# A change to a kernel

A Trainium2 kernel in Tile. Each change is traced through the code before it is run; then its result is given, and at the end why.

## The inputs

From the reference program:

~~~python
D_MODEL = 2048
BATCH = 1
SEQ = 256
DEPTH = 1
N_MEM = 256
MIX_W = D_MODEL // 2
GLA_HEADS = 4
GLA_DV = MIX_W // GLA_HEADS
GLA_DK = GLA_DV // 2
GLA_RANK = 16
GLA_TAU = 16.0
GLA_CHUNK = 64
SB_HEADS = 8
SB_DH = MIX_W // SB_HEADS
SB_BLOCK = 128
MEM_HEADS = 4
MEM_DH = MIX_W // MEM_HEADS
N_BRANCH = 3
D_FF = int(math.ceil(8 * D_MODEL / 3 / 256) * 256)
EPS = 1e-6
SPLIT_SIZES = [
    GLA_HEADS * GLA_DK,
    GLA_HEADS * GLA_DK,
    GLA_HEADS * GLA_DV,
    GLA_HEADS * GLA_DV,
    GLA_RANK,
    SB_HEADS * SB_DH,
    SB_HEADS * SB_DH,
    SB_HEADS * SB_DH,
    MEM_HEADS * MEM_DH,
    N_BRANCH * D_MODEL,
]
IN_W = int(sum(SPLIT_SIZES))
SPLIT_POINTS = [int(p) for p in np.cumsum(SPLIT_SIZES)[:-1]]
kernel_name = "hybrid_gla_stickbreaking_memxattn_gated"
_drawn_inputs = setup_inputs
def setup_inputs(seed: int = 0) -> dict:
    key = jax.random.key(seed)
    ks = jax.random.split(key, 24)
    L, D = DEPTH, D_MODEL
    def w(k, shape, fan_in):
        return jax.random.normal(k, shape, jnp.float32) * (fan_in ** -0.5)
    def gain(k, shape):
        return 1.0 + 0.02 * jax.random.normal(k, shape, jnp.float32)
    return {
        "x": jax.random.normal(ks[0], (BATCH, SEQ, D), jnp.float32),
        "mem": jax.random.normal(ks[1], (BATCH, N_MEM, D), jnp.float32),
        "attn_norm": gain(ks[2], (L, D)),
        "w_in": w(ks[3], (L, D, IN_W), D),
        "gla_w_a2": w(ks[4], (L, GLA_RANK, GLA_HEADS * GLA_DK), GLA_RANK),
        "gla_b_a": 0.1 * jax.random.normal(ks[5], (L, GLA_HEADS * GLA_DK), jnp.float32),
        "gla_out_norm": gain(ks[6], (L, GLA_DV)),
        "w_br_gla": w(ks[7], (L, GLA_HEADS * GLA_DV, D), GLA_HEADS * GLA_DV),
        "sb_q_norm": gain(ks[8], (L, SB_DH)),
        "sb_k_norm": gain(ks[9], (L, SB_DH)),
        "w_br_sb": w(ks[10], (L, SB_HEADS * SB_DH, D), SB_HEADS * SB_DH),
        "mem_norm": gain(ks[11], (L, D)),
        "w_mem_kv": w(ks[12], (L, D, 2 * MEM_HEADS * MEM_DH), D),
        "mem_q_norm": gain(ks[13], (L, MEM_DH)),
        "mem_k_norm": gain(ks[14], (L, MEM_DH)),
        "w_br_mem": w(ks[15], (L, MEM_HEADS * MEM_DH, D), MEM_HEADS * MEM_DH),
        "w_o": w(ks[16], (L, D, D), D),
        "ffn_norm": gain(ks[17], (L, D)),
        "w_gate_up": w(ks[18], (L, D, 2 * D_FF), D),
        "w_down": w(ks[19], (L, D_FF, D), D_FF),
    }
def setup_inputs(seed=0):
    import zlib
    import numpy as np
    out = dict(_drawn_inputs(seed))
    spreads = {}
    factors = {'attn_norm': 3.408,
     'gla_b_a': 4.056,
     'gla_out_norm': 8.0,
     'sb_q_norm': 29.378,
     'sb_k_norm': 25.3,
     'mem_norm': 8.0,
     'mem_q_norm': 8.0,
     'mem_k_norm': 8.0,
     'ffn_norm': 12.112}
    for name, (base, spread) in spreads.items():
        noise = np.random.default_rng([zlib.crc32(name.encode()), seed]).standard_normal(out[name].shape)
        drawn = base * np.exp(spread * noise) if base else spread * noise
        out[name] = __import__('jax').numpy.asarray(drawn.astype(out[name].dtype))
    for name, factor in factors.items():
        out[name] = (out[name] * factor).astype(out[name].dtype)
    return out
~~~

## The kernel

This version passes the check below.

~~~python
from contextlib import ExitStack
import numpy as np
import concourse.bass as bass
import concourse.tile as tile
from concourse import mybir
from concourse._compat import with_exitstack
F32 = mybir.dt.float32
F32R = mybir.dt.float32r
I32 = mybir.dt.int32
AF = mybir.ActivationFunctionType
ALU = mybir.AluOpType
AX = mybir.AxisListType
P = 128
T = 256
D = 2048
KD = D // P
NB = 512
KG = 4
MIX = 1024
GH, GDK, GDV, GR, GC = 4, 128, 256, 16, 64
SH, SD = 8, 128
MH, MD = 4, 256
FF = 5632
EPS = 1e-6
TAU = 16.0
SP = KG
PAD = 96
A_GA = 3072
O_GQ, O_GK, O_GV, O_GR, O_SQ = 0, 512, 1024, 2048, 3072
O_SK, O_SV, O_MQ, O_G = O_SQ + MIX, O_SQ + 2 * MIX, O_SQ + 3 * MIX, O_SQ + 4 * MIX
VECS = {
    "mem_norm": 16,
    "attn_norm": 16,
    "ffn_norm": 16,
    "mem_k_norm": 2,
    "mem_q_norm": 2,
    "gla_out_norm": 2,
    "sb_q_norm": 1,
    "sb_k_norm": 1,
}
C_ID, C_STRICT, C_CAUSAL = 0, P, 2 * P
C_R = 3 * P
R_LATER, R_ONES, R_TRI, R_REST, R_IND = (P * i for i in range(5))
R_W = R_IND + 2
C_W = C_R + R_W
def constants():
    i, j = np.arange(P)[:, None], np.arange(P)[None, :]
    same = (i // GC) == (j // GC)
    blocks = [
        i == j,
        i < j,
        (i <= j) & same,
        i > j,
        np.ones((P, P), bool),
        (i <= j) & same,
        (i > j) & same,
        (i // GC) == np.arange(P // GC)[None, :],
    ]
    scale = [1, 1, 1, 1, 1, 1 / TAU, 1 / TAU, 1 / TAU]
    return np.concatenate([b.astype(np.float32) * np.float32(s) for b, s in zip(blocks, scale)], 1)
@with_exitstack
def trunk(ctx: ExitStack, tc: tile.TileContext, a, out):
    nc = tc.nc
    PS = bass.MemoryType.PSUM
    dve, act, pe = nc.vector, nc.scalar, nc.tensor
    const = ctx.enter_context(tc.tile_pool(name="const", bufs=1))
    IT = 2 * NB
    dram = ctx.enter_context(tc.tile_pool(name="dram", bufs=1, space=bass.MemoryType.DRAM))
    free_raw, splits, turn = [], [], [0]
    def widen(name, raw, w):
        pool = ctx.enter_context(tc.tile_pool(name=name, bufs=1, side="right", reuse_waits="tile"))
        free_raw.extend([(pool, raw)] * raw)
        splits.extend([(pool, w)] * w)
    pad = ctx.enter_context(tc.tile_pool(name="pad", bufs=1, side="right"))
    pad.tile([P, PAD], F32, name="pad")
    widen("ring1", 3, 4)
    small = ctx.enter_context(tc.tile_pool(name="small", bufs=2))
    main = ctx.enter_context(tc.tile_pool(name="main", bufs=1))
    xpool = ctx.enter_context(tc.tile_pool(name="xpool", bufs=1))
    ps = ctx.enter_context(tc.tile_pool(name="ps", bufs=4, space=PS))
    def acc():
        return ps.tile([P, NB], F32, tag="acc", name="acc", bufs=4)
    def tmp():
        return ps.tile([P, NB], F32, tag="tmp", name="tmp", bufs=4)
    background = []
    def step():
        while background:
            try:
                return next(background[0])
            except StopIteration:
                background.pop(0)
    def flush():
        while background:
            step()
    def pipelined(stages, n, gap):
        for r in range(n + gap * (len(stages) - 1)):
            for i in reversed(range(len(stages))):
                j = r - gap * i
                if 0 <= j < n:
                    stages[i](j)
                    yield
    def split(hi, lo, src, scale=None):
        if scale is None:
            act.copy(hi, src)
            dve.tensor_tensor(lo, src, hi.bitcast(F32), op=ALU.subtract)
        else:
            act.activation(hi, src, AF.Copy, scale=scale)
            dve.scalar_tensor_tensor(lo, src, scale, hi.bitcast(F32), op0=ALU.mult, op1=ALU.subtract)
    def rsqrt_mean(ss, n, width):
        m = small.tile([P, width], F32, name="rs_m", bufs=4)
        dve.tensor_scalar(m[:], ss, 1.0 / n, EPS, op0=ALU.mult, op1=ALU.add)
        h = small.tile([P, width], I32, name="rs_h", bufs=4)
        dve.tensor_scalar(h[:], m[:].bitcast(I32), 1, None, op0=ALU.logical_shift_right)
        yi = small.tile([P, width], I32, name="rs_i", bufs=4)
        dve.tensor_scalar(yi[:], h[:], float(0x5F3759DF), -1.0, op0=ALU.subtract, op1=ALU.mult)
        y = yi[:].bitcast(F32)
        for k in range(4):
            t = small.tile([P, width], F32, name="rs_t", bufs=4)
            dve.scalar_tensor_tensor(t[:], y, -0.5, y, op0=ALU.mult, op1=ALU.mult)
            dve.tensor_tensor(t[:], t[:], m[:], op=ALU.mult)
            yn = small.tile([P, width], F32, name=f"rs_y{k}", bufs=4)
            dve.scalar_tensor_tensor(yn[:], t[:], 1.5, y, op0=ALU.add, op1=ALU.mult)
            y = yn[:]
        return y
    def loads():
        slot = free_raw.pop(0)
        buf = slot[0].tile([P, KG, NB], F32, tag="raw", name="raw", bufs=slot[1])
        return buf, lambda: free_raw.append(slot)
    def parts():
        turn[0] += 1
        pool, n = splits[turn[0] % len(splits)]
        return [pool.tile([P, IT], F32R, tag=f"w{x}", name=f"w{x}", bufs=n) for x in "hl"]
    def piece():
        return kit.tile([P, NB], F32, tag="cv", name="cv", bufs=8)
    def gemm(xs, w, c0, row0=0, first=(), load=nc.sync.dma_start):
        o = [acc() for _ in range(2)]
        nk = len(xs)
        sizes = list(first)
        sizes += [min(KG, nk - k) for k in range(sum(sizes), nk, KG)]
        k0 = 0
        for n in sizes:
            xp = [x() if callable(x) else x for x in xs[k0 : k0 + n]]
            raw, done = loads()
            r0 = row0 + k0
            load(raw[:, :n], w[c0 // NB, :, r0 : r0 + n])
            for g in range(0, n, 2):
                m = min(2, n - g)
                wh, wl = (x[:].rearrange("p (k n) -> p k n", k=2) for x in parts())
                split(wh[:, :m], wl[:, :m], raw[:, g : g + m])
                if g + m == n:
                    done()
                for t in range(2):
                    s = slice(t * P, (t + 1) * P)
                    for j in range(m):
                        xh, xl = xp[g + j]
                        k = k0 + g + j
                        pe.matmul(o[t][:], xh[:, s], wh[:, j], start=k == 0, stop=False)
                        pe.matmul(o[t][:], xh[:, s], wl[:, j], start=False, stop=False)
                        pe.matmul(o[t][:], xl[:, s], wh[:, j], start=False, stop=k == nk - 1)
                step()
            k0 += n
        return o
    def sgemm(xs, forms, w, blks, p, row0=0, late=False):
        nk = len(xs)
        o = {(t, j): acc() for t in range(2) for j in range(2)}
        x0, x1 = tmp(), tmp()
        c, q, loaded, begun = {}, {}, {}, set()
        def load(j, k):
            raw, done = loads()
            n = min(KG, nk - k)
            nc.sync.dma_start(raw[:, :n], w[blks[j], :, row0 + k : row0 + k + n])
            return raw, done
        def mm(dst, xp, wh, wl, last):
            xh, xl = xp
            pe.matmul(dst[:], xh, wh, start=id(dst) not in begun, stop=False, skip_group_check=True)
            begun.add(id(dst))
            pe.matmul(dst[:], xh, wl, start=False, stop=False, skip_group_check=True)
            pe.matmul(dst[:], xl, wh, start=False, stop=last, skip_group_check=True)
        def half(raw, g):
            wh, wl = (x[:].rearrange("p (k n) -> p k n", k=2) for x in parts())
            split(wh, wl, raw[:, g : g + 2])
            return wh, wl
        def prod(dst, left, b, last, *sums):
            for g in range(0, p, 2):
                for to, of in sums:
                    x, y = (q[i][0][:, g : g + 2] for i in (to, of))
                    dve.tensor_tensor(x, x, y, op=ALU.add)
                wh, wl = half(q[b][0], g)
                for i in range(2):
                    mm(dst, left[g + i], wh[:, i], wl[:, i], last and g + i == p - 1)
                step()
        def single(h, t):
            return [[x[:, t * P : (t + 1) * P] for x in xs[h * SP + i]] for i in range(SP)]
        def formed(f):
            return [[x[:, f, i] for x in forms] for i in range(SP)]
        def put(at, *src):
            if late or at[0]:
                c[at] = piece()
                dst = c[at][:]
            else:
                dst = o[at][:]
                begun.add(id(o[at]))
            if len(src) == 1:
                act.copy(dst, src[0][:])
            else:
                dve.tensor_tensor(dst, src[0][:], src[1][:], op=ALU.subtract)
        def fetch(i, j, k):
            q[i] = load(j, k)
            loaded.update({(j, k + g): (q[i][0], g, None) for g in range(p, SP, 2)})
        def p1():
            fetch(21, 0, SP)
            prod(x0, single(1, 0), 21, False)
            put((0, 0), x0)
        def p2(last):
            fetch(11, 0, 0)
            prod(o[0, 0], single(0, 0), 11, last)
        def p3(last):
            if 12 not in q:
                fetch(12, 1, 0)
            prod(o[0, 1], formed(0), 12, last)
        def q4(last):
            prod(o[1, 0], single(0, 1), 11, last, (11, 21))
        def p5():
            fetch(22, 1, SP)
            prod(x1, formed(1), 21, True, (21, 22))
            c["p5"] = piece()
            act.copy(c["p5"][:], x1[:])
        def p6():
            if 12 not in q:
                fetch(12, 1, 0)
            nc.gpsimd.dma_start(q[22][0][:, :p], q[12][0][:, :p], accum_op=ALU.add)
            prod(x0, formed(2), 21, False, (21, 12))
            put((0, 1), c["p5"], x0)
        def p7():
            prod(x0, formed(3), 22, True)
            put((1, 0), x0)
            put((1, 1), c["p5"], x0)
        def rest(j, k, last):
            if (j, k) not in loaded:
                raw, done = load(j, k)
                loaded.update({(j, k + g): (raw, g, done if g or k + 2 == nk else None) for g in (0, 2)})
            raw, g, done = loaded[j, k]
            wh, wl = half(raw, g)
            if done:
                done()
            for t in range(2):
                for i in range(2):
                    xp = [x[:, t * P : (t + 1) * P] for x in xs[k + i]]
                    mm(o[t, j], xp, wh[:, i], wl[:, i], (t, j) in last and i == 1)
            step()
        r0, r1 = ([(rest, j, k) for k in range(2 * SP, nk, 2)] for j in range(2))
        l21, l22, l11, l12 = (
            [(rest, j, k + g) for g in range(p, SP, 2)] for j, k in ((0, SP), (1, SP), (0, 0), (1, 0))
        )
        a, b, e, f, g, h, i = ((x,) for x in (p1, p2, p3, q4, p5, p6, p7))
        if late:
            seq = [a, *l21, b, *l11, *r0, *r1[:1], (flush,), g, *l22, *r1[1:2], h, e, *l12, *r1[2:3], i, f, *r1[3:]]
        elif p == SP:
            seq = [a, g, *r0[:2], h, *r0[2:], e, *r1[:2], i, b, *r1[2:3], f, *r1[3:]]
        else:
            seq = [a, *l21, g, *r0[:2], h, *r0[2:], e, *l12, *r1[:1], i, *l22, b, *l11, *r1[1:3], f, *r1[3:]]
        uses = {21: [a, g, h, f, *l21], 22: [g, h, i, *l22], 11: [b, f, *l11], 12: [h, e, *l12]}
        into = {p2: [(0, 0)], p3: [(0, 1)], q4: [(1, 0)]}
        todo = [into.get(x[0], [(t, x[1]) for t in range(2)] if len(x) > 1 else []) for x in seq]
        gone = []
        for n, (what, *args) in enumerate(seq):
            left = {at for later in todo[n + 1 :] for at in later}
            last = [at for at in todo[n] if at not in left]
            what(*args, *([last] if args else [bool(last)] if what in into else []))
            for x, by in uses.items():
                if (what, *args) in by and not any(y in by for y in seq[n + 1 :]):
                    q[x][1]()
            for j in range(2):
                if j not in gone and (p7,) not in seq[n + 1 :] and not {(0, j), (1, j)} & left:
                    gone.append(j)
                    def result(t, j=j):
                        if (t, j) in c:
                            dve.tensor_tensor(c[t, j][:], o[t, j][:], c[t, j][:], op=ALU.add)
                            return c[t, j][:]
                        return o[t, j][:]
                    yield j, result
    def make_forms(parts, place):
        def add(dst, a, b, op=ALU.add):
            dve.tensor_tensor(dst, a, b, op=op)
        def make():
            a = {}
            for k in range(2):
                for i in range(2):
                    at = piece()
                    a[i, k] = at[:].rearrange("p (k t) -> p k t", k=SP)
                    n = 0
                    for h, l in parts:
                        m = h.shape[1]
                        lo, hi = max(k * SP, n), min((k + 1) * SP, n + m)
                        if lo < hi:
                            add(
                                a[i, k][:, lo - k * SP : hi - k * SP],
                                *(x[:, lo - n : hi - n, i * P : (i + 1) * P].bitcast(F32) for x in (h, l)),
                            )
                        n += m
                yield
            a11, a12, a21, a22 = a[0, 0], a[0, 1], a[1, 0], a[1, 1]
            add(a21, a22, a21, ALU.subtract)
            add(a22, a12, a22, ALU.subtract)
            add(a12, a21, a12, ALU.subtract)
            add(a11, a11, a12)
            yield
            for f, s in enumerate((a11, a21, a12, a22)):
                split(place[0][:, f], place[1][:, f], s)
                if f % 2:
                    yield
        background.append(make())
        return place
    def transpose(dst, src):
        pe.transpose(dst, src, ident)
    def load_T(tiles, src, gain, stage):
        have, at = set(), []
        for h, l in tiles:
            at += [(h[:, k], l[:, k]) for k in range(h.shape[1])]
        def chunk(k):
            if k not in have:
                g, G = (k, 1) if k < 2 else (k // 2 * 2, 2)
                have.update(range(g, g + G))
                r = stage.tile([P, 2, T], F32, name="xraw", tag="xraw", bufs=6)
                (nc.scalar if g == 0 and src is a["memT"] else nc.sync).dma_start(
                    r[:, :G], src[g * P : (g + G) * P, :].rearrange("(g p) t -> p g t", p=P)
                )
                if g == 0 and src is a["memT"]:
                    first()
                for j in range(G):
                    split(*at[g + j], r[:, j], gain[:, g + j : g + j + 1])
            return at[k]
        return [lambda k=k: chunk(k) for k in range(KD)]
    def token_rstd(name, src, r, n):
        ss = const.tile([P, 2], F32, name=f"{name}_ss")
        for t in range(2):
            raw, done = loads()
            x = raw[:].rearrange("p g n -> p (g n)")
            nc.sync.dma_start(x, src[t * P : (t + 1) * P, :])
            act.activation(x, x, AF.Square, accum_out=ss[:, t : t + 1])
            done()
            yield
        y = rsqrt_mean(ss[:], D, 2)
        dve.tensor_copy(r[:], y)
        dve.tensor_scalar(n[:], y, -1.0, None, op0=ALU.mult)
    def evac(dst, o, rstd):
        for t in range(2):
            act.activation(dst[:, t], o[t][:], AF.Copy, scale=rstd[:, t : t + 1])
    def project(dst, xs, w, c0, rstd):
        for n in range(0, MIX, NB):
            evac(dst[:, :, n : n + NB], gemm(xs, w, c0 + n), rstd)
    def normed_T(dst, src, heads, dim, gain, scratch):
        ss = small.tile([P, 2, heads], F32, name="hn_ss")
        for t in range(2):
            for n in range(0, MIX, NB):
                sq = scratch()
                act.activation(sq[:], src[:, t, n : n + NB], AF.Square)
                dve.tensor_reduce(
                    ss[:, t, n // dim : (n + NB) // dim],
                    sq[:].rearrange("p (h d) -> p h d", d=dim),
                    axis=AX.X,
                    op=ALU.add,
                )
            yield
        y = rsqrt_mean(ss[:].rearrange("p t h -> p (t h)"), dim, 2 * heads)
        for t in range(2):
            v = src[:, t].rearrange("p (h d) -> p h d", h=heads)
            dve.tensor_tensor(
                v, v, y[:, t * heads : (t + 1) * heads].unsqueeze(2).to_broadcast([P, heads, dim]), op=ALU.mult
            )
            yield
        yield
        e = dim // P
        for c in range(0, 8, 2 * e):
            for q in range(e):
                p = tmp()
                for i in range(2):
                    ch = c + q + i * e
                    for t in range(2):
                        transpose(p[:, i * T + t * P : i * T + (t + 1) * P], src[:, t, ch * P : (ch + 1) * P])
                d = dst[:, c + q : c + q + e + 1 : e, :]
                dve.tensor_scalar(
                    d, p[:].rearrange("p (c t) -> p c t", c=2), gain[:, q : q + 1], None, op0=ALU.mult
                )
                yield
    w_in, w_kv = a["w_in"], a["w_mem_kv"]
    vecs = const.tile([P, sum(VECS.values())], F32, name="vecs")
    def first():
        nc.scalar.dma_start(vecs[:], a["vecs"])
        act.preload_act_table_set("natural_log_exp_and_others")
    gain, i = {}, 0
    for n, cols in VECS.items():
        gain[n] = vecs[:, i : i + cols]
        i += cols
    g_mem, g_attn, g_ffn = gain["mem_norm"], gain["attn_norm"], gain["ffn_norm"]
    g_mk, g_mq, g_sk = gain["mem_k_norm"], gain["mem_q_norm"], gain["sb_k_norm"]
    g_gla = gain["gla_out_norm"]
    opool = tc.alloc_tile_pool(name="opool", bufs=2)
    sec = tc.alloc_tile_pool(name="sec", bufs=1)
    def section(name, tag):
        return sec.tile([P, 2, MIX], F32, tag=tag, name=name)
    def pair(name):
        t = main.tile([P, 2, 2, MIX], F32, tag="resid", name=name)
        return t[:, 0], t[:, 1]
    def chunks(t):
        return t.rearrange("p a b -> p (a b)").rearrange("p (c t) -> p c t", c=8)
    mk, mkT = section("mk", "a"), chunks(section("mkT", "b")[:])
    mv, mqT = pair("mv_mqT")
    mqT = chunks(mqT)
    mempool = tc.alloc_tile_pool(name="mempool", bufs=2)
    zeros = mempool.tile([P, NB], mybir.dt.bfloat16, name="zeros", bufs=1)
    dve.memset(zeros[:], 0.0)
    idle = tmp()
    for _ in range(8):
        pe.matmul(idle[:], zeros[:, :P], zeros[:], start=True, stop=True)
    def outT():
        return [opool.tile([P, 8, T], F32R, tag=f"o{x}", name=f"o{x}") for x in "hl"]
    mems = load_T([outT(), outT()], a["memT"], g_mem, mempool)
    cst = const.tile([P, C_R], F32, name="cst")
    cr = const.tile([P, R_W], F32R, name="cr")
    r_mem, nr_mem, r_x, nr_x = (const.tile([P, 2], F32, name=n) for n in ("r_mem", "nr_mem", "r_x", "nr_x"))
    def load_consts():
        raw, done = loads()
        r = raw[:].rearrange("p g n -> p (g n)")
        nc.sync.dma_start(r[:, :C_W], a["consts"])
        act.copy(cst[:], r[:, :C_R])
        act.copy(cr[:], r[:, C_R:C_W])
        done()
        yield
    o = gemm(mems, w_kv, 0, first=(1, 1, 2))
    ident = cst[:, C_ID : C_ID + P]
    strict = cst[:, C_STRICT : C_STRICT + P]
    causal = cst[:, C_CAUSAL : C_CAUSAL + P]
    xtiles = [xpool.tile([P, KD, T], F32R, name=f"xT{x}", tag=f"xT{x}") for x in "hl"]
    xs = load_T([xtiles], a["xT"], g_attn, mempool)
    ind = cr[:, R_IND : R_IND + 2]
    later, ones, tri, rest = (cr[:, i : i + P] for i in (R_LATER, R_ONES, R_TRI, R_REST))
    g_sqs = const.tile([P, 1], F32, name="g_sqs")
    dve.tensor_scalar(g_sqs[:], gain["sb_q_norm"], SD**-0.5, None, op0=ALU.mult)
    background += [token_rstd("mem", a["mem"], r_mem, nr_mem), load_consts()]
    o1 = gemm(mems, w_kv, NB)
    flush()
    evac(mk[:, :, :NB], o, r_mem)
    evac(mk[:, :, NB:], o1, r_mem)
    def load_x():
        for k in range(0, KD, 2):
            xs[k]()
            yield
    background.append(normed_T(mkT, mk, MH, MD, g_mk, lambda: mempool.tile([P, NB], F32, name="hn_sq", tag="hn")))
    background.append(load_x())
    background.append(token_rstd("x", a["x"], r_x, nr_x))
    project(mv, mems, w_kv, MIX, r_mem)
    flush()
    xs = [x() for x in xs]
    mempool.release()
    att = tc.alloc_tile_pool(name="att", bufs=2)
    def ring(tag, bufs, dtype=F32):
        return att.tile([P, NB], dtype, tag=tag, name=tag, bufs=bufs)
    def ra():
        return ring("ra", 4)
    def rb():
        return ring("rb", 2)
    def rc():
        return ring("rc", 2, F32R)
    def rd():
        return ring("rd", 2, F32R)
    o_mem = outT()
    m_pr, m_prT = {}, {}
    def m_scores(h):
        s = tmp()
        sv = s[:].rearrange("p (t m) -> p t m", t=2)
        for t in range(2):
            for e in range(2):
                c = 2 * h + e
                pe.matmul(sv[:, t], mqT[:, c, t * P : (t + 1) * P], mkT[:, c, :], start=e == 0, stop=e == 1)
        mx = small.tile([P, 2], F32, name="mx")
        dve.tensor_reduce(mx[:], sv, axis=AX.X, op=ALU.max)
        dve.tensor_scalar(mx[:], mx[:], -(MD**-0.5), None, op0=ALU.mult)
        m_pr[h] = pr = ra()[:].rearrange("p (a b) -> p a b", a=2)
        sm = small.tile([P, 2], F32, name="sm")
        for t in range(2):
            act.activation(
                pr[:, t], sv[:, t], AF.Exp, bias=mx[:, t : t + 1], scale=MD**-0.5, accum_out=sm[:, t : t + 1]
            )
        dve.reciprocal(sm[:], sm[:])
        for t in range(2):
            dve.tensor_scalar(pr[:, t], pr[:, t], sm[:, t : t + 1], None, op0=ALU.mult)
    def m_turn(h):
        pr = m_pr.pop(h)
        pt = tmp()
        for m in range(2):
            for t in range(2):
                transpose(pt[:, m * T + t * P : m * T + (t + 1) * P], pr[:, t, m * P : (m + 1) * P])
        m_prT[h] = prT = rb()[:].rearrange("p (a b) -> p a b", a=2)
        act.copy(prT.rearrange("p m t -> p (m t)"), pt[:])
    def m_out(h):
        prT = m_prT.pop(h)
        o = tmp()
        for e in range(2):
            for m in range(2):
                pe.matmul(
                    o[:, e * T : (e + 1) * T],
                    mv[:, m, h * MD + e * P : h * MD + (e + 1) * P],
                    prT[:, m],
                    start=m == 0,
                    stop=m == 1,
                )
        split(*(x[:, 2 * h : 2 * h + 2].rearrange("p c t -> p (c t)") for x in o_mem), o[:])
    mq = section("mq", "d")
    project(mq, xs, w_in, O_MQ, r_x)
    background.append(normed_T(mqT, mq, MH, MD, g_mq, ra))
    background.append(pipelined((m_scores, m_turn, m_out), MH, 1))
    sq = section("sq", "a")
    project(sq, xs, w_in, O_SQ, r_x)
    sk = section("sk", "d")
    sqT = None
    evac(sk[:, :, :NB], gemm(xs, w_in, O_SK), r_x)
    flush()
    skT, sv_ = pair("skT_sv")
    skT = chunks(skT)
    sqT = chunks(section("sqT", "b")[:])
    background.append(normed_T(sqT, sq, SH, SD, g_sqs, ra))
    evac(sk[:, :, NB:], gemm(xs, w_in, O_SK + NB), r_x)
    background.append(normed_T(skT, sk, SH, SD, g_sk, ra))
    project(sv_, xs, w_in, O_SV, r_x)
    o_sb = outT()
    W = 3 * P
    def diagonal(x):
        return x[:, :W].rearrange("p (b q) -> p b q", b=3)[:, 0:3:2, :]
    strict2 = strict.unsqueeze(1).to_broadcast([P, 2, P])
    s_l, s_n = {}, {}
    def s_scores(h):
        z = tmp()
        pe.matmul(z[:, 0:T], skT[:, h, 0:P], sqT[:, h, :], start=True, stop=True)
        pe.matmul(z[:, T:W], skT[:, h, P:T], sqT[:, h, P:T], start=True, stop=True)
        s_l[h] = ls = ra()
        act.activation(ls[:, :W], z[:, :W], AF.Abs)
        act.activation(ls[:, :W], ls[:, :W], AF.Exp, scale=-1.0)
        act.activation(ls[:, :W], ls[:, :W], AF.Ln, bias=1.0)
        nl = rb()
        dve.scalar_tensor_tensor(nl[:, :W], z[:, :W], 0.0, ls[:, :W], op0=ALU.max, op1=ALU.add)
        dve.scalar_tensor_tensor(ls[:, :W], z[:, :W], 0.0, ls[:, :W], op0=ALU.min, op1=ALU.subtract)
        dve.tensor_tensor(diagonal(nl), diagonal(nl), strict2, op=ALU.mult)
        s_n[h] = nh, nlo = rc(), rd()
        split(nh[:, :W], nlo[:, :W], nl[:, :W])
    def s_rest(h):
        ls = s_l[h]
        r = tmp()
        for i, n in enumerate(s_n.pop(h)):
            pe.matmul(r[:, :W], later, n[:, :W], start=i == 0, stop=False)
            pe.matmul(r[:, P:T], ones, n[:, T:W], start=False, stop=i == 1)
        dve.tensor_tensor(ls[:, :W], ls[:, :W], r[:, :W], op=ALU.subtract)
        act.activation(ls[:, :W], ls[:, :W], AF.Exp)
        dve.tensor_tensor(diagonal(ls), diagonal(ls), strict2, op=ALU.mult)
    def s_out(h):
        ls = s_l.pop(h)
        o = tmp()
        pe.matmul(o[:, 0:T], sv_[:, 0, h * SD : (h + 1) * SD], ls[:, 0:T], start=True, stop=False)
        pe.matmul(o[:, P:T], sv_[:, 1, h * SD : (h + 1) * SD], ls[:, T:W], start=False, stop=True)
        split(o_sb[0][:, h], o_sb[1][:, h], o[:, :T])
    flush()
    background.append(pipelined((s_scores, s_rest, s_out), SH, 1))
    gqk, gv = section("gqk", "a"), section("gv", "d")
    project(gqk, xs, w_in, O_GQ, r_x)
    project(gv, xs, w_in, O_GV, r_x)
    a2 = att.tile([GR, 512], F32, name="a2", bufs=1)
    nc.scalar.dma_start(a2[:], a["gla_w_a2"])
    ba = att.tile([P, 512], F32, name="ba", bufs=1)
    nc.scalar.dma_start(ba[:], a["gla_b_a"])
    raw, done = loads()
    raw = raw[:].rearrange("p g n -> p (g n)").rearrange("p (k n) -> p k n", k=KD)
    nc.sync.dma_start(raw, a["w_ga"])
    p = tmp()
    for k0 in range(0, KD, 8):
        hi, lo = (x[:].rearrange("p (k n) -> p k n", k=8) for x in parts())
        split(hi, lo, raw[:, k0 : k0 + 8])
        if k0 == 8:
            done()
        for j in range(8):
            xh, xl = xs[k0 + j]
            pe.matmul(p[:, :T], hi[:, j], xh, start=k0 + j == 0, stop=False)
            pe.matmul(p[:, :T], hi[:, j], xl, start=False, stop=False)
            pe.matmul(p[:, :T], lo[:, j], xh, start=False, stop=k0 + j == KD - 1)
    gaT = att.tile([GR, T], F32, name="gaT", bufs=1)
    dve.tensor_copy(gaT[:], p[:GR, :T])
    flush()
    def sigmoid(dst, o, t, table):
        if table:
            act.activation(dst, o, AF.Sigmoid, scale=r_x[:, t : t + 1])
        else:
            act.activation(dst, o, AF.Exp, scale=nr_x[:, t : t + 1])
            dve.tensor_scalar(dst, dst, 3e38, None, op0=ALU.min)
            act.activation(dst, dst, AF.Ln, bias=1.0)
            act.activation(dst, dst, AF.Exp, scale=-1.0)
    def gate():
        return att.tile([P, NB], F32, tag="sg", name="sg", bufs=2)[:]
    S = [att.tile([P, GDV], F32, name=f"S{h}", bufs=1) for h in range(GH)]
    o_gla, g_og = [], []
    causal4 = causal.bitcast(I32).unsqueeze(1).to_broadcast([P, GH, P])
    gr = section("gr", "b")
    def gla():
        for t in range(2):
            u = tmp()
            pe.matmul(u[:], gaT[:, t * P : (t + 1) * P], a2[:], start=True, stop=True)
            ls = ra()
            dve.scalar_tensor_tensor(ls[:], u[:], r_x[:, t : t + 1], ba[:], op0=ALU.mult, op1=ALU.add)
            e = rb()
            act.activation(e[:], ls[:], AF.Abs)
            act.activation(e[:], e[:], AF.Exp, scale=-1.0)
            act.activation(e[:], e[:], AF.Ln, bias=1.0)
            dve.scalar_tensor_tensor(ls[:], ls[:], 0.0, e[:], op0=ALU.min, op1=ALU.subtract)
            lh, ll = rc(), rd()
            split(lh[:], ll[:], ls[:])
            yield
            yield
            yield
            b, bl, dc = tmp(), tmp(), tmp()
            for dst, w in ((b, tri), (bl, rest)):
                pe.matmul(dst[:], w, lh[:], start=True, stop=False)
                pe.matmul(dst[:], w, ll[:], start=False, stop=True)
            for h in range(GH):
                for i, l in enumerate((lh, ll)):
                    pe.matmul(
                        dc[:, 2 * h : 2 * h + 2], l[:, h * GDK : (h + 1) * GDK], ind, start=i == 0, stop=i == 1
                    )
            qe, ke, kd = ra(), ra(), ra()
            act.activation(qe[:], b[:], AF.Exp)
            act.activation(ke[:], b[:], AF.Exp, scale=-1.0)
            act.activation(kd[:], bl[:], AF.Exp)
            dec = small.tile([P, 2 * GH], F32, name="g_dec")
            act.activation(dec[:], dc[:, : 2 * GH], AF.Exp)
            dve.scalar_tensor_tensor(qe[:], gqk[:, t, :512], GDK**-0.5, qe[:], op0=ALU.mult, op1=ALU.mult)
            dve.tensor_tensor(ke[:], gqk[:, t, 512:], ke[:], op=ALU.mult)
            dve.tensor_tensor(kd[:], gqk[:, t, 512:], kd[:], op=ALU.mult)
            yield
            yield
            turned = []
            for src in (qe, ke):
                p = tmp()
                for h in range(GH):
                    transpose(p[:, h * P : (h + 1) * P], src[:, h * GDK : (h + 1) * GDK])
                turned.append(rb()[:].rearrange("p (h t) -> p h t", h=GH))
                dve.tensor_copy(turned[-1].rearrange("p h t -> p (h t)"), p[:])
                yield
            qeT, keT = turned
            yield
            p = tmp()
            for h in range(GH):
                pe.matmul(p[:, h * P : (h + 1) * P], keT[:, h], qeT[:, h], start=True, stop=True)
            sT = ra()[:].rearrange("p (h t) -> p h t", h=GH)
            nc.gpsimd.memset(sT, 0.0)
            dve.copy_predicated(sT, causal4, p[:].rearrange("p (h t) -> p h t", h=GH))
            yield
            yield
            og = opool.tile([P, GH, GDV], F32, name="g_og", tag="g_og")
            ss = small.tile([P, GH], F32, name="g_ss")
            o = [tmp(), tmp()]
            ov = [o[h // 2][:, h % 2 * GDV : (h % 2 + 1) * GDV] for h in range(GH)]
            vh = [gv[:, t, h * GDV : (h + 1) * GDV] for h in range(GH)]
            for c in range(2):
                s = slice(c * GC, (c + 1) * GC)
                for h in range(GH):
                    if c == 0:
                        pe.matmul(ov[h], sT[:, h], vh[h], start=h % 2 == 0, stop=False, skip_group_check=True)
                    if (t, c) != (0, 0):
                        pe.matmul(ov[h][s], qeT[:, h, s], S[h][:], start=False, stop=c == 1, skip_group_check=True)
                if (t, c) != (1, 1):
                    d = [tmp(), tmp()]
                    for h in range(GH):
                        dh = d[h // 2][:, h % 2 * GDV : (h % 2 + 1) * GDV]
                        pe.matmul(dh, kd[s, h * GDK : (h + 1) * GDK], vh[h][s], start=True, stop=True)
                        if (t, c) == (0, 0):
                            dve.tensor_copy(S[h][:], dh)
                        else:
                            f = dec[:, 2 * h + c : 2 * h + c + 1]
                            dve.scalar_tensor_tensor(S[h][:], S[h][:], f, dh, op0=ALU.mult, op1=ALU.add)
                    yield
                    yield
            for h in range(GH):
                act.activation(og[:, h], ov[h], AF.Square, accum_out=ss[:, h : h + 1])
                dve.tensor_copy(og[:, h], ov[h])
            y = rsqrt_mean(ss[:], GDV, GH)
            yield
            dve.tensor_tensor(og[:], og[:], y.unsqueeze(2).to_broadcast([P, GH, GDV]), op=ALU.mult)
            yield
            ogf = og[:].rearrange("p h d -> p (h d)")
            dve.tensor_tensor(ogf, ogf, gr[:, t], op=ALU.mult)
            yield
            g_og.append(ogf)
    def gla_T():
        o_gla.extend(outT())
        for t, ogf in enumerate(g_og):
            for c in range(0, 8, 4):
                for e_ in range(2):
                    p = tmp()
                    for q in range(2):
                        ch = c + e_ + 2 * q
                        transpose(p[:, q * P : (q + 1) * P], ogf[:, ch * P : (ch + 1) * P])
                    split(
                        *(x[:, c + e_ : c + e_ + 3 : 2, t * P : (t + 1) * P] for x in o_gla),
                        p[:, :T].rearrange("p (c t) -> p c t", c=2),
                        g_gla[:, e_ : e_ + 1],
                    )
                    yield
    for n in range(0, MIX, NB):
        o = gemm(xs, w_in, O_GR + n)
        if n == 0:
            background.append(gla())
        for t in range(2):
            sg = gate()
            sigmoid(sg, o[t][:], t, False)
            v = gr[:, t, n : n + NB]
            act.activation(v, o[t][:], AF.Copy, scale=r_x[:, t : t + 1])
            dve.tensor_tensor(v, v, sg, op=ALU.mult)
    def to_chunks(src, n, hi, lo, gain):
        yield
        for c in range(0, 4, 2):
            p = tmp()
            for q in range(2):
                for t in range(2):
                    i = n + (c + q) * P
                    transpose(p[:, q * T + t * P : q * T + (t + 1) * P], src[t][:, i : i + P])
            if gain is None:
                split(*(x[:, c : c + 2].rearrange("p c t -> p (c t)") for x in (hi, lo)), p[:])
            else:
                for q in range(2):
                    i = n // P + c + q
                    split(hi[:, c + q], lo[:, c + q], p[:, q * T : (q + 1) * T], gain[:, i : i + 1])
            yield
    merged = main.tile([P, 2, D], F32, name="merged", tag="resid")
    def merge(g, y, n, first):
        for t in range(2):
            m = merged[:, t, n : n + NB]
            if first:
                dve.tensor_tensor(m, y[t][:], g[t], op=ALU.mult)
            else:
                dve.tensor_tensor(g[t], y[t][:], g[t], op=ALU.mult)
                dve.tensor_tensor(m, m, g[t], op=ALU.add)
    def pairs(t):
        return [(t[0][:, k], t[1][:, k]) for k in range(8)]
    xo = pairs(o_mem)
    for n in range(0, D, NB):
        g = gemm(xs, w_in, O_G + n)
        sg = [gate() for _ in range(2)]
        for t in range(2):
            sigmoid(sg[t], g[t][:], t, False)
        merge(sg, gemm(xo, a["w_br_mem"], n), n, True)
    flush()
    att.release()
    sec.release()
    widen("ring2", 2, 1)
    kit = mrg = tc.alloc_tile_pool(name="mrg", bufs=1, reuse_waits="tile")
    def form_tiles(name):
        return [kit.tile([P, 4, SP, P], F32R, name=f"{name}{x}", bufs=1) for x in "hl"]
    sx = make_forms([xtiles], form_tiles("sx"))
    background.append(gla_T())
    tm, later_on = [], []
    for b, w_br in ((1, "w_br_sb"), (0, "w_br_gla")):
        if b == 0:
            flush()
        xo = pairs((o_gla, o_sb)[b])
        for n0 in range(0, D, 2 * NB):
            gs = []
            k = (b * D + n0) // NB
            for _, result in sgemm(xs, sx, a["w_gate"], (k, k + 1), 4, late=b == 1 and n0 == 0):
                gs.append([piece()[:] for t in range(2)])
                for t in range(2):
                    act.activation(gs[-1][t], result(t), AF.Sigmoid, scale=r_x[:, t : t + 1])
            if b == 0 and n0 > 0:
                sm_ = make_forms(tm[:1], form_tiles("sx"))
            for n, g in zip((n0, n0 + NB), gs):
                merge(g, gemm(xo, a[w_br], n), n, False)
                if b == 0:
                    if n == n0:
                        tm.append(outT())
                    part = [x[:, n // NB % 2 * 4 : n // NB % 2 * 4 + 4] for x in tm[-1]]
                    (background if len(tm) == 1 else later_on).append(
                        to_chunks([merged[:, t] for t in range(2)], n, *part, None)
                    )
    background += later_on
    ms = pairs(tm[0]) + pairs(tm[1])
    hh = xpool.tile([P, KD, T], F32R, name="hh", tag="xTh")
    hl = xpool.tile([P, KD, T], F32R, name="hl", tag="xTl")
    x2 = None
    x2d = dram.tile([P, 2, D], F32, name="x2d")
    ss = small.tile([P, 2, 4], F32, name="x2_ss", bufs=1)
    for n0 in range(0, D, 2 * NB):
        xr = []
        for n in (n0, n0 + NB):
            xr.append(opool.tile([P, 2, NB], F32, name="xr", tag="g_og"))
            nc.sync.dma_start(xr[-1][:], a["x"][:, n : n + NB].rearrange("(t p) n -> p t n", p=P))
        for j, result in sgemm(ms, sm_, a["w_o"], (n0 // NB, n0 // NB + 1), 4, late=n0 == 0):
            if x2 is None:
                x2 = main.tile([P, 2, D], F32, name="x2", tag="resid")
            n = n0 + j * NB
            for t in range(2):
                v = x2[:, t, n : n + NB]
                dve.tensor_tensor(v, result(t), xr[j][:, t], op=ALU.add)
                act.activation(xr[j][:, t], v, AF.Square, accum_out=ss[:, t, n // NB : n // NB + 1])
                nc.gpsimd.dma_start(x2d[:, t, n : n + NB], v)
            k = n // P
            background.append(
                to_chunks([x2[:, t] for t in range(2)], n, hh[:, k : k + 4], hl[:, k : k + 4], g_ffn)
            )
    hs = [(hh[:, k], hl[:, k]) for k in range(KD)]
    s2 = small.tile([P, 2], F32, name="s2")
    dve.tensor_reduce(s2[:], ss[:], axis=AX.X, op=ALU.add)
    r2 = const.tile([P, 2], F32, name="r2")
    dve.tensor_copy(r2[:], rsqrt_mean(s2[:], D, 2))
    mrg.release()
    opool.release()
    kit = ctx.enter_context(tc.tile_pool(name="ffn", bufs=1, reuse_waits="tile"))
    widen("ring3", 0, 1)
    sf = make_forms([(hh, hl)], form_tiles("sf"))
    NF = FF // NB
    for part in (range(0, 4), range(4, 8), range(8, NF)):
        fs, tiles = [], []
        for i in part:
            for j, result in sgemm(hs, sf, a["w_gate_up"], (i, NF + i), 4, late=i == 0):
                if j == 0:
                    g = [piece()[:] for t in range(2)]
                    for t in range(2):
                        act.activation(g[t], result(t), AF.Silu, scale=r2[:, t : t + 1])
                    continue
                u = [piece()[:] for t in range(2)]
                for t in range(2):
                    dve.scalar_tensor_tensor(u[t], result(t), r2[:, t : t + 1], g[t], op0=ALU.mult, op1=ALU.mult)
            f = [kit.tile([P, 4, T], F32R, name=f"f{x}", bufs=4) for x in "hl"]
            background.append(to_chunks(u, 0, *f, None))
            tiles.append(f)
            fs += [(f[0][:, k], f[1][:, k]) for k in range(4)]
            if len(tiles) == 2:
                sd = main.tile([P, 2, 4, SP, P], F32R, name="sd", tag="resid")
                sd = make_forms(tiles, [sd[:, 0], sd[:, 1]])
        final = part[-1] == NF - 1
        if final:
            x2s = [kit.tile([P, D], F32, tag=f"sf{x}", name="x2s", bufs=1) for x in "hl"]
            for t in range(2):
                nc.gpsimd.dma_start(x2s[t][:], x2d[:, t])
        def stored(n, result, width=NB):
            for t in range(2):
                for c in range(0, NB, width):
                    v = x2s[t][:, n + c : n + c + width]
                    dve.tensor_tensor(v, v, result(t)[:, c : c + width], op=ALU.add)
                    nc.sync.dma_start(out[t * P : (t + 1) * P, n + c : n + c + width], v)
        for n0 in range(0, D, 2 * NB):
            if final and n0 > 0:
                for n in (n0, n0 + NB):
                    o = gemm(fs, a["w_down"], n, row0=4 * part[0])
                    stored(n, lambda t: o[t], NB // 2 if n + NB == D else NB)
                continue
            blks = (n0 // NB, n0 // NB + 1)
            for j, result in sgemm(fs, sd, a["w_down"], blks, 4, row0=4 * part[0]):
                n = n0 + j * NB
                if final:
                    stored(n, result)
                    continue
                for t in range(2):
                    v = piece()
                    act.copy(v[:], result(t))
                    nc.gpsimd.dma_start(x2d[:, t, n : n + NB], v[:], accum_op=ALU.add)
def kernel(**inputs):
    import concourse.bacc as bacc
    from concourse.bass_utils import run_bass_kernel_spmd
    def cols(v):
        return np.ascontiguousarray(v.reshape(-1, P).T)
    v = {k: np.asarray(x)[0] for k, x in inputs.items()}
    arrays = {
        "x": v["x"],
        "xT": np.ascontiguousarray(v["x"].T),
        "mem": v["mem"],
        "memT": np.ascontiguousarray(v["mem"].T),
        "gla_b_a": np.ascontiguousarray(np.broadcast_to(v["gla_b_a"], (P, v["gla_b_a"].size))),
        "consts": constants(),
    }
    def tiled(w):
        k, n = w.shape
        return np.ascontiguousarray(w.reshape(k // P, P, n // NB, NB).transpose(2, 1, 0, 3))
    w = v["w_in"]
    arrays["w_ga"] = np.ascontiguousarray(w[:, A_GA : A_GA + P].reshape(KD, P, P).transpose(1, 0, 2))
    w = np.concatenate([w[:, :A_GA], w[:, A_GA + GR :]], 1)
    arrays["w_in"] = tiled(np.concatenate([w[:, :O_G], w[:, O_G + 2 * D :]], 1))
    arrays["w_gate"] = tiled(w[:, O_G : O_G + 2 * D])
    arrays["gla_w_a2"] = v["gla_w_a2"]
    arrays["vecs"] = np.concatenate([cols(v[n]) for n in VECS], 1)
    for n in ("w_mem_kv", "w_br_gla", "w_br_sb", "w_br_mem"):
        arrays[n] = tiled(v[n])
    arrays["w_o"] = tiled(v["w_o"])
    arrays["w_gate_up"] = tiled(v["w_gate_up"])
    arrays["w_down"] = tiled(v["w_down"])
    nc = bacc.Bacc("TRN2", target_bir_lowering=False, num_devices=1, dynamic_dma_scratch_size=2048)
    a = {
        n: nc.dram_tensor(f"in_{n}", x.shape, mybir.dt.from_np(x.dtype), kind="ExternalInput").ap()
        for n, x in arrays.items()
    }
    out = nc.dram_tensor("out", (T, D), F32, kind="ExternalOutput").ap()
    with tile.TileContext(nc) as tc:
        trunk(tc, a, out)
    r = run_bass_kernel_spmd(nc, [{f"in_{n}": x for n, x in arrays.items()}], core_ids=[0])
    return r.results[0]["out"][None]
~~~

## The check

Each version is built for the chip and then run in the instruction-level simulator with its race detector on. The run must end, and the outputs must be finite and agree with the reference within bounds. A version can fail by a data race, a semaphore race, a deadlock, NaN or inf, wrong values, a read of memory that it has not written, or a refusal by the build. The simulator fills memory that was never written with NaN and refuses most reads of bytes that still belong to an earlier tile. Tile gives a tile its slot at its first write; tiles of one tag take their slots in the order in which the code first writes them, while other ready work may be reordered; a deadlock over slots is found when the kernel is built.

## Change 1, to the kernel above

~~~diff
--- before.py
+++ after.py
@@ -82,7 +82,7 @@
         return ps.tile([P, NB], F32, tag="acc", name="acc", bufs=4)
     def tmp():
         return ps.tile([P, NB], F32, tag="tmp", name="tmp", bufs=4)
-    background = []
+    background, making = [], set()
     def step():
         while background:
             try:
@@ -193,6 +193,9 @@
             return [[x[:, t * P : (t + 1) * P] for x in xs[h * SP + i]] for i in range(SP)]
         def formed(f):
             return [[x[:, f, i] for x in forms] for i in range(SP)]
+        def made():
+            while id(forms) in making:
+                step()
         def put(at, *src):
             if late or at[0]:
                 c[at] = piece()
@@ -254,7 +257,7 @@
         )
         a, b, e, f, g, h, i = ((x,) for x in (p1, p2, p3, q4, p5, p6, p7))
         if late:
-            seq = [a, *l21, b, *l11, *r0, *r1[:1], (flush,), g, *l22, *r1[1:2], h, e, *l12, *r1[2:3], i, f, *r1[3:]]
+            seq = [a, *l21, b, *l11, *r0, *r1[:1], (made,), g, *l22, *r1[1:2], h, e, *l12, *r1[2:3], i, f, *r1[3:]]
         elif p == SP:
             seq = [a, g, *r0[:2], h, *r0[2:], e, *r1[:2], i, b, *r1[2:3], f, *r1[3:]]
         else:
@@ -298,17 +301,20 @@
                                 *(x[:, lo - n : hi - n, i * P : (i + 1) * P].bitcast(F32) for x in (h, l)),
                             )
                         n += m
+                    yield
+            a11, a12, a21, a22 = a[0, 0], a[0, 1], a[1, 0], a[1, 1]
+            for f, dst, x, y, op in (
+                (1, a21, a22, a21, ALU.subtract),
+                (3, a22, a12, a22, ALU.subtract),
+                (2, a12, a21, a12, ALU.subtract),
+                (0, a11, a11, a12, ALU.add),
+            ):
+                add(dst, x, y, op)
                 yield
-            a11, a12, a21, a22 = a[0, 0], a[0, 1], a[1, 0], a[1, 1]
-            add(a21, a22, a21, ALU.subtract)
-            add(a22, a12, a22, ALU.subtract)
-            add(a12, a21, a12, ALU.subtract)
-            add(a11, a11, a12)
-            yield
-            for f, s in enumerate((a11, a21, a12, a22)):
-                split(place[0][:, f], place[1][:, f], s)
-                if f % 2:
-                    yield
+                split(place[0][:, f], place[1][:, f], dst)
+                yield
+            making.remove(id(place))
+        making.add(id(place))
         background.append(make())
         return place
     def transpose(dst, src):
@@ -748,7 +754,7 @@
     flush()
     att.release()
     sec.release()
-    widen("ring2", 2, 1)
+    widen("ring2", 3, 1)
     kit = mrg = tc.alloc_tile_pool(name="mrg", bufs=1, reuse_waits="tile")
     def form_tiles(name):
         return [kit.tile([P, 4, SP, P], F32R, name=f"{name}{x}", bufs=1) for x in "hl"]
@@ -789,7 +795,7 @@
         for n in (n0, n0 + NB):
             xr.append(opool.tile([P, 2, NB], F32, name="xr", tag="g_og"))
             nc.sync.dma_start(xr[-1][:], a["x"][:, n : n + NB].rearrange("(t p) n -> p t n", p=P))
-        for j, result in sgemm(ms, sm_, a["w_o"], (n0 // NB, n0 // NB + 1), 4, late=n0 == 0):
+        for j, result in sgemm(ms, sm_, a["w_o"], (n0 // NB, n0 // NB + 1), 2, late=n0 == 0):
             if x2 is None:
                 x2 = main.tile([P, 2, D], F32, name="x2", tag="resid")
             n = n0 + j * NB
@@ -816,7 +822,7 @@
     for part in (range(0, 4), range(4, 8), range(8, NF)):
         fs, tiles = [], []
         for i in part:
-            for j, result in sgemm(hs, sf, a["w_gate_up"], (i, NF + i), 4, late=i == 0):
+            for j, result in sgemm(hs, sf, a["w_gate_up"], (i, NF + i), 4 if i else 2, late=i == 0):
                 if j == 0:
                     g = [piece()[:] for t in range(2)]
                     for t in range(2):
~~~

### Trace

1. The diff, hunk by hunk.
 - `background, making = [], set()`: a host-side set is added.
 - `made()` steps the background queue while `id(forms)` is in `making`.
 - The late `seq` has `(made,)` where `(flush,)` stood.
 - `make()` yields more often and interleaves adds with splits on the four `cv` pieces and `place`.
 - `widen("ring2", 3, 1)`: raw slots go from 2 to 3, 8 KiB more.
 - The `w_o` sgemm takes p = 2 instead of 4, for both n0.
 - The `w_gate_up` sgemm takes p = 2 when i is 0.

2. Space. A raw slot is 4*512*4 = 8192 B.
 - In the merge phase: const about 4 KiB, pad 384 B, ring1 24+32 = 56 KiB, small about 2.5, main 16, xpool 32, opool 32+8 = 40, mrg 16+16 = 32, ring2 24+8 = 32. Total is about 215 KiB.
 - The ffn phase: 4+0.4+56+2.5+16+32+32+8 (ring3)+64 is also about 215 KiB.
 - The Trainium skill's SBUF page gives 224 KiB active less the DMA-descriptor scratch. The kernel asks for `dynamic_dma_scratch_size=2048`, which leaves about 222 KiB. The sum fits if that argument replaces the usual 16 KiB, which the printed lines suggest but do not prove.

3. Do the raw slots run out? In the late order with p = 2, blocks 21, 11, 22 and 12 are held together after `h`, and `r1[2:3]` adds one, so five are held. `free_raw` has 3+3 = 6. The pop never meets an empty list.

4. Is p = 2 arithmetic complete? `prod` runs g = 0 only, over chunks 0,1 paired with 4,5. `fetch` records (0,6), (1,6), (0,2) and (1,2) in `loaded`, with g = 2.
 - `l21`, `l22`, `l11` and `l12` read columns 2:4 of the same raws. The in-place sums touch only `g : g + 2` with g = 0, and the accumulating DMA only `:p`, so columns 2:4 stay original.
 - The `uses` lists include each l entry, so no raw is freed early.
 - `q4` ends at g+i = 1 = p-1 and stops there. `begun` gives at most one start per bank. The arithmetic holds.

5. The form algebra. Old: a21 = a22-a21; a22 = a12-a22; a12 = a21-a12; a11 += a12. The new adds keep that order. Form 1 is split from a21 before a12 changes, and a21 is not altered later; form 3 from a22, 2 from a12 and 0 from a11 are equally final when split. The f indices match the old enumeration (a11, a21, a12, a22). The values are unchanged.

6. Does `made` terminate and guard the forms? `place` is the same list that is passed as `forms`, so the ids match. `making.remove` runs on the `next` after the last yield, and `step` reaches it. `p5` and later readers of `formed` come after `made`, so the forms themselves are written first.

7. Yield counts of `make()`. Old: one per k (2), one after the adds, two in the splits: 5. New: one per (k, i) (4), then two for each of four forms (8): 12. Everything queued behind `make()` can now start up to seven steps later. The question is whether some reader depended on the old pace.

8. Candidate: the `w_o` sgemm. Its xs are `ms = pairs(tm[0]) + pairs(tm[1])`, and `tm[1]` is written only by the two `to_chunks` generators in `later_on`. They join the queue by `background += later_on`, behind the `sm_` maker.
 - Queue state when `sm_` is made (b = 0, n0 = 1024): the two `tm[0]` converters (3 yields each) have been drained by four steps of the n = 512 gemm and the many steps of the n0 = 1024 gate sgemm. The queue is empty, then holds `make()` alone.
 - The n = 1024 merge: `gemm(xo, ...)` has 8 chunks, sizes 4 and 4, two steps each: 4 steps. The n = 1536 merge: 4 more. Total 8.
 - `later_on` is then appended.

9. Steps inside the late `w_o` sgemm before the first `r0`, with p = 2: `a` 1, `l21` 1, `b` 1, `l11` 1. The total is now 12, exactly the twelve yields of `make()`. No `to_chunks` has begun.
 - First `r0` trip, `rest(0, 8)`: `xs[k + i]` is ms[8] and ms[9], that is `tm[1]` columns 0 and 1. Its `mm` calls precede its own `step()`.
 - Step 13 retires `make()` and enters `to_chunks` for n = 1024, whose first act is a bare `yield`.
 - `rest(0, 10)` reads columns 2,3, and still nothing is written. Step 14 writes columns 0,1.
 - `rest(0, 12)` reads columns 4,5. Step 15 writes columns 2,3.
 - `rest(0, 14)` reads columns 6,7. Step 16 resumes the first converter to its end and enters the second at its bare yield.
 - So all four r0 trips read `tm[1]` columns before any line writes them.

10. Did the old code escape this? There 5 yields were spent within the 8 merge steps, leaving the queue empty. `a` and `b` gave 2 steps each: bare yield, columns 0,1, columns 2,3, then the next converter's yield. `rest(0, 8)` then read written columns, and its step wrote 4,5, ahead of `rest(0, 12)`. The agreement confirms the counting.

11. Could tracking repair the order? Dependencies follow the order in which the code issues accesses. A matmul issued before the split has no writer to wait for, and `made` stands after `*r0, *r1[:1]`, too late, besides waiting only for the forms. `outT()` gives `tm[1]` tiles whose first write comes after these reads, so the bytes belong to no write of this tile.

12. Another place: `w_gate_up` at i = 0. The hh converters stand ahead of the `sf` maker in the queue, so slower forms do not delay hh columns 8 to 15.

13. Weighing. The space sum is a small doubt. The read of `tm[1]` before its first write is fixed by host-side step counts and occurs on every schedule. The forecast is a read of unwritten bytes, or of bytes of an earlier `oh`/`ol` tile, in the first `w_o` sgemm.

Verdict before the run: it reads memory that it has not written, or goes out of bounds (chance of passing: 4 in 100).

### Result

The version read memory that it had not written, or went out of bounds.

~~~text
RuntimeError: Attempt to read data for sbuf tensor oh_6557 (id: 1076) accessed memory that's potentially conflicting with
  - oh_4831 (line 423, id: 782)
~~~

## Trying a fix

Steps 8 to 11 found this. The message's `oh_6557` is likely `tm[1]`, read unwritten by the first `w_o` sgemm's `r0` trips; `oh_4831` is the earlier tile on its bytes. The repair must emit both converters in `later_on` ahead of the remaining `make()` yields.

~~~diff
--- before.py
+++ after.py
@@ -784,5 +784,5 @@
                         to_chunks([merged[:, t] for t in range(2)], n, *part, None)
                     )
-    background += later_on
+    background[:0] = later_on
     ms = pairs(tm[0]) + pairs(tm[1])
     hh = xpool.tile([P, KD, T], F32R, name="hh", tag="xTh")
~~~

The four steps of `a`, `l21`, `b` and `l11` now write columns 0 to 3 and enter the second converter; the steps of `rest(0, 8)` and `rest(0, 10)` write 4,5 and 6,7, each before its reader. `made` still drains the four yields left in the form maker before `p5`. Three of its `cv` pieces still overlap `c[0, 0]`, four of eight slots. Later unsimulated code, such as the `w_gate_up` sgemm with p = 2, is the remaining doubt. Chance of passing: 88 in 100.

The patched version passed the check.

The run confirms that with the converters first no read comes before its write; the patched version was not run on a chip. The patch cures the fault by reordering the queue, adds no wait, and gives up no hunk of the change; only the rest of the form maker is issued later, and `made` still finishes it before `p5`. The forecast gave `made` too much: of the four yields left, `rest(0, 12)`, `rest(0, 14)` and `rest(1, 8)` take three, and `made` takes only the last and retires the generator. The run tested the hunks together, so none is proven alone. The "must" in the forecast was too strict: emptying the queue before the first `r0` trip would also issue the writes before their readers.

## Why change 1 failed

The rule, from the code and the check's description: a read waits only for a write issued before it, so the host-side queue must reach each writer before the reader is issued. Before the change, the short form maker ended within the merge steps, and that pace alone protected these reads; `flush` stood after `*r0` and protected nothing here. By the code, a chip would multiply stale bytes and give wrong values; not run.

The trace in hindsight. The forecast was right. Steps 7 to 9 decided it, and the counts of steps 8 and 9 hold; step 10 explains the old pace correctly.

Step 3 is false in "five are held". `12` has its last use in `l12`, so it is freed before `r1[2:3]`; the raw of `r1[:1]` is freed by `r1[1:2]`. The peak is 4 of 6 slots, so its conclusion stands.

Step 11 is false for two trips in "whose first write comes after these reads": by step 9's own count, step 14 writes columns 0,1 of `tm[1]` before `rest(0, 12)` and `rest(0, 14)`. Those two read columns that are still unwritten in a tile already begun; `rest(0, 8)` and `rest(0, 10)` precede its first write.

Step 2 left the scratch size open. The simulator's message shows that the build placed the kernel. Step 12 holds: columns 8 and 9 of `hh` are written in `a`, before `rest(0, 8)`. The trace named no second fault, and the patched version met none.

To carry over. When a change adds yields to a generator in a shared host-side queue, count the steps up to each reader of the generators queued behind it. Check that every write is issued before its first read, since waiting for the changed generator alone does not cover the others.
